# Adaptive-norm transformer block with four mixing branches and a feed-forward network

A Trainium2 kernel in raw Bass, and a series of changes to it. Each change is traced through the code, then its result is given.

The kernel normalises eight token tiles of `x`, modulates them with columns derived from `w_ada`, runs a convolution branch and three attention branches, mixes them through gates, and ends with a feed-forward network. SP issues the DMAs, PE does the matmuls and transposes, ACT takes roots, exponentials and the high parts of split operands, Pool forms many of the low parts and sums, and DVE does the remaining elementwise work. Operands of the large products are split into high and low parts, and `product` issues three matmuls accumulated in PSUM. All ordering between engines is by named counting semaphores, and `Order` counts same-engine dependencies on DVE, ACT and Pool. Buffers rotate by index, such as `ada_raw[n % 3]`, `lg[s]` and `sink_e[:, u % 4, :]`.

## The inputs

The reference program's inputs, by name, type and shape:

~~~text
x: float32 [1, 1024, 1024]
c: float32 [1, 1024]
w_ada: float32 [1, 1024, 6144]
b_ada: float32 [1, 6144]
norm_g: float32 [1, 4, 1024]
w_in: float32 [1, 1024, 6856]
conv_w: float32 [1, 3, 256]
fox_bias: float32 [1, 4]
swa_sinks: float32 [1, 4]
w_branch: float32 [1, 4, 256, 1024]
w_o: float32 [1, 1024, 1024]
w_gate: float32 [1, 1024, 2816]
w_up: float32 [1, 1024, 2816]
w_down: float32 [1, 2816, 1024]
~~~

## The kernel

This version passes the check below. Parts that the changes do not touch are left out, as marked.

~~~python
from contextlib import ExitStack, contextmanager
import concourse.bass as bass
from concourse import mybir
F32 = mybir.dt.float32
F32R = mybir.dt.float32r
BF16 = mybir.dt.bfloat16
ALU = mybir.AluOpType
ACT = mybir.ActivationFunctionType
P = 128
D = 1024
L = 1024
KT = D // P
TT = L // P
HALF = 512
HD = 64
HEADS = 4
BW = 256
BT = BW // P
FF = -(-8 * D // (3 * 256)) * 256
FT = FF // P
FG = FT // 2
TOPK = min(256, L // 4)
KB0 = TOPK // P
WINDOW = 128
EPS = 1e-6
BIG = 1e30
TAKEN = -3e38
VD, VF, VS, VWI, VFF = 0, 64, 320, 448, 452
VN = 456
T_IDX, T_CONV, T_FOX, T_SWA, T_AFS = 0, 3, 9, 13, 16
T_DSA = T_AFS + 3 * KT
T_GD = T_DSA + 3
T_WO = T_GD + KT
T_FFN = T_WO + KT
GT = (KT + BT) * P
FFN_AT = (0, 1, 3, 5)
FFN_AHEAD = ((1,), (2, 3), (4, 5), (6,))
U_FOX, U_SWA, U_DSA = 0, HEADS * TT, HEADS * TT + TT
O_FOX, O_SWA, O_DSA = 0, 2 * TT, 3 * TT
MIX0 = 1
class Order:
    def __init__(self, eng, sem):
        self.eng, self.sem, self.base, self.k = eng, sem, 0, 0
    def mark(self, ins):
        ins.then_inc(self.sem, 1)
        self.k += 1
    def wait(self):
        self.eng.wait_ge(self.sem, self.base + self.k)
    def then_wait(self, ins):
        self.mark(ins)
        self.wait()
    @contextmanager
    def loop(self, n, per):
        start = self.base + self.k
        with self.eng.Fori(0, n) as i:
            self.base, self.k = start + i * per, 0
            yield i
            assert self.k == per, (self.k, per)
        self.base, self.k = start + n * per, 0
def build(nc, x, w_z, w_v, w_gates, w_o, w_ffn, w_ada, cols, rows, per_head, consts, window_bias, distance, out):
    with ExitStack() as ctx:
        def sb(name, shape, dt=F32):
            return ctx.enter_context(nc.sbuf_tensor(name, shape, dt))
        def sem(name):
            return ctx.enter_context(nc.semaphore(name))
# ... lines 66 to 83 left out
        diag = sb("diag", [P, 2, P])
        top8 = sb("top8", [P, TT - KB0, 8])
        mx = sb("mx", [P, 2, 4])
        neg = sb("neg", [P, 2, 4])
        den = sb("den", [P, 4, 4])
        rec = sb("rec", [P, 2, 4])
        sink_e = sb("sink_e", [P, 4, 4])
        eps = sb("eps", [P, 1])
        lf = sb("lf", [P, 3, TT * HEADS])
        ps = ctx.enter_context(nc.psum_tensor("ps", [P, 8, HALF], F32))
        mix_dram = nc.dram_tensor("mix_dram", (P, KT, L), F32, kind="Internal").ap()
        ident, tri, upper, ones, minus = (const[:, i, :] for i in range(5))
        c_col, g0_col, g2_col = col_pack[:, 0:8], col_pack[:, 8:16], col_pack[:, 16:24]
# ... lines 97 to 123 left out
        act2 = [sig, prj]
        def y_hi(buf):
            return y_t[:, buf, 0]
        def y_lo(buf):
            return y_t[:, buf, 1]
        vw = y_t[:, :, :, :, :].rearrange("p a b c n -> p (a b c n)")
        vw_hi_flat, vw_lo_flat = vw[:, 0:KT * VN], vw[:, 4 * L:4 * L + KT * VN]
        vw_hi, vw_lo = (v.rearrange("p (k n) -> p k n", k=KT) for v in (vw_hi_flat, vw_lo_flat))
        vw_half = [slice(i * KT // 2 * VN, (i + 1) * KT // 2 * VN) for i in range(2)]
        s_pack = sem("s_pack")
        s_rows = sem("s_rows")
        s_xt = [sem(f"s_xt{t}") for t in range(TT)]
        s_x = sem("s_x")
        s_ada = [sem(f"s_ada{i}") for i in range(3)]
        s_ada_used = sem("s_ada_used")
# ... lines 139 to 208 left out
        def group_of(u):
            kind, b, h = units[u]
            if kind == "fox":
                return O_FOX + h // 2 * TT + b, h % 2 == 0, h % 2 == 1
            if kind == "swa":
                return O_SWA + b, True, True
            return O_DSA + b, h == 0, h == HEADS - 1
        def group_bank(u):
            return ps[:, 2 + group_of(u)[0] % 2, :]
        def group_turned(u, y):
            kind, b, h = units[u]
            src = group_bank(u)[:, BW:2 * BW].rearrange("p (c n) -> p c n", c=BT)
            q = slice(b * P, (b + 1) * P)
            if kind == "fox":
                return y[:, h // 2, q], src[:, 0]
            return y[:, :, q], src
        def window_cols(ap, b):
            v = ap.rearrange("p (h n) -> p h n", h=HEADS)
            return v[:, :, P:2 * P] if b == 0 else v
        def logits_ps(u):
            return ps[:, 4 + 2 * (u % 2):6 + 2 * (u % 2), :].rearrange("p a n -> p (a n)")
# ... lines 230 to 245 left out
        def w_slot(T):
            return T % 2
        def gate_tiles(T):
            return T_AFS <= T < T_DSA or T_GD <= T < T_WO
        def width(T):
            return GT if gate_tiles(T) else D
        branch_buf = {"A": 0, "F": 1, "S": 0, "D": 1}
        afs = [("A", T_AFS), ("F", T_AFS + KT), ("S", T_AFS + 2 * KT)]
        block = ctx.enter_context(nc.Block())
        @block.sync
        def _(sp):
            sp.dma_start(col_pack[:, :], cols).then_inc(s_pack, 16)
            sp.dma_start(head_pack[:, :], per_head).then_inc(s_pack, 16)
            sp.dma_start(const[:, :, :], consts).then_inc(s_pack, 16)
            def ada_load(n, chunk, k):
                if n >= 3:
                    sp.wait_ge(s_ada_used, n - 2)
                sp.dma_start(ada_raw[n % 3], w_ada[chunk, k]).then_inc(s_ada[n % 3], 16)
            def tile_load(T, src, i=0, step=0):
                if T >= 2:
                    sp.wait_ge(s_w_lo, T - 1 + i * step)
                sp.dma_start(raw[:, T % 2, 0:src.shape[-1]], src).then_inc(s_raw[T % 2], 16)
            def x_load(t):
                sp.dma_start(xs[:, t], x[t * P:(t + 1) * P, :]).then_inc(s_xt[t], 16)
            x_load(0)
            x_load(1)
            for chunk in range(2):
                for k in range(KT):
                    ada_load(chunk * KT + k, chunk, k)
                sp.dma_start(raw_v[:, vw_half[chunk]], w_v[:, vw_half[chunk]]).then_inc(s_rawv, 16)
            for t in range(2, TT):
                x_load(t)
            for T in range(T_AFS):
                tile_load(T, w_z[T])
                if T == T_CONV:
                    sp.wait_ge(s_h, 2 * TT)
                    sp.dma_start(region_d[:, :], window_bias).then_inc(s_table, 16)
            with sp.Fori(0, 3 * KT // 2) as i:
                for j in range(2):
# ... lines 285 to 287 left out
            for dt in range(KT):
                sp.wait_ge(s_mix, MIX0 + 2 * (2 * KT + dt + 1))
                sp.dma_start(mix_dram[:, dt, :], z[:, dt]).then_inc(s_spill, 16)
            sp.dma_start(region_d[:, :], distance).then_inc(s_table, 16)
            tile_load(T_DSA + 2, w_z[T_AFS + 2])
            for j in range(2):
                tile_load(T_GD + j, w_gates[3 * KT + j])
            sp.wait_ge(s_of, O_DSA + TT)
            sp.wait_ge(s_spill, 16 * KT)
            for dt in range(KT):
                sp.dma_start(z[:, dt], mix_dram[:, dt, :]).then_inc(s_refill, 16)
            for k in range(KT):
                for j in range(4):
                    ada_load(2 * KT + 4 * k + j, 2 + j, k)
                T = T_GD + 2 + k
                tile_load(T, w_gates[3 * KT + T - T_GD] if T < T_WO else w_o[T - T_WO])
            sp.wait_ge(s_ada_used, 6 * KT)
            for j in range(2):
                sp.dma_start(ada_raw[1 + j], rows[j:j + 1, :].partition_broadcast(P)).then_inc(s_rows, 16)
                sp.dma_start(g_row[j], rows[2 + j:3 + j, :].partition_broadcast(P)).then_inc(s_rows, 16)
            for dt in range(2, 4):
                tile_load(T_WO + dt, w_o[dt])
            sp.wait_ge(s_mod, 4)
            for t in range(TT):
                sp.dma_start(x1[:, t], x[t * P:(t + 1) * P, :]).then_inc(s_x, 16)
            for dt in range(4, KT):
                tile_load(T_WO + dt, w_o[dt])
# ... lines 315 to 317 left out
            for t in range(TT):
                sp.wait_ge(s_final, t + 1)
                sp.dma_start(out[t * P:(t + 1) * P, :], x1[:, t]).then_inc(s_out, 16)
            sp.wait_ge(s_out, 16 * TT)
        @block.tensor
        def _(pe):
            def product(o, a_hi, a_lo, m_hi, m_lo, first, last):
                pe.matmul(o, a_hi, m_hi, start=first, stop=False)
                pe.matmul(o, a_hi, m_lo, start=False, stop=False)
                return pe.matmul(o, a_lo, m_hi, start=False, stop=last)
            def tile_half(o, slot, half, k0=0, n=KT, m_hi=h_hi, m_lo=h_lo):
                for k in range(n):
                    w = slice((k0 + k) * P, (k0 + k + 1) * P)
                    c = slice(half * HALF, (half + 1) * HALF)
                    mm = product(o, w_t[:, slot, 0, w], w_t[:, slot, 1, w], m_hi[:, k, c], m_lo[:, k, c],
                                 k == 0, k == n - 1)
                return mm
            def turn_x(t):
                pe.wait_ge(s_norm, t + 1)
                if t >= 2:
                    pe.wait_ge(s_hval, 2 * (t - 1))
                for k in range(KT):
                    mm = pe.transpose(ps[:, 2 * (t % 2) + k // 4, (k % 4) * P:(k % 4 + 1) * P],
                                      xs[:, t, k * P:(k + 1) * P], ident)
                mm.then_inc(s_ht, 1)
            def norm_x1(t):
                pe.wait_ge(s_norm, TT + t + 1)
                pe.wait_ge(s_hval, 2 * (TT + t - 1))
                for k in range(KT):
                    mm = pe.matmul(ps[:, 2 * (t % 2) + k // 4, (k % 4) * P:(k % 4 + 1) * P],
                                   x1[:, t, k * P:(k + 1) * P], diag[:, t % 2, :], start=True, stop=True)
                mm.then_inc(s_ht, 1)
            pe.wait_ge(s_pack, 48)
            for t in range(2):
                turn_x(t)
            for c in range(2):
                pe.wait_ge(s_ada_used, (c + 1) * KT)
                for k in range(KT):
                    mm = pe.matmul(ps[:, 5, c * KT + k:c * KT + k + 1], ada_sum1[:, c, k * P:(k + 1) * P],
                                   ones[:, 0:1], start=True, stop=True)
            mm.then_inc(s_mod, 1)
            def token_major(t):
                pe.wait_ge(s_h, 2 * (t + 1))
                if t >= 2:
                    pe.wait_ge(s_vn, t - 1)
                c = slice(t * P, (t + 1) * P)
                for k in range(KT):
                    if t == 0 and k == KT // 2:
                        pe.wait_ge(s_vw_lo, 2)
                    mm = product(ps[:, 4 + t % 2, 0:VN], h_hi[:, k, c], h_lo[:, k, c], vw_hi[:, k, :],
                                 vw_lo[:, k, :], k == 0, k == KT - 1)
                mm.then_inc(s_v, 1)
            pe.wait_ge(s_vw_lo, 1)
            pe.wait_ge(s_mod, 2)
            for t in range(2, TT):
                turn_x(t)
                token_major(t - 2)
            token_major(TT - 2)
            token_major(TT - 1)
            def z_group(T0, n):
                for T in range(T0, T0 + n):
                    pe.wait_ge(s_w_lo, T + 1)
                    for half in range(2):
                        e = 2 * T + half
                        if e >= 2:
                            pe.wait_ge(s_zf, e - 1)
                        tile_half(ps[:, half, :], T % 2, half).then_inc(s_z, 1)
# ... lines 385 to 402 left out
            def forget_sums(h0):
                for j in range(2):
                    pe.wait_ge(s_fu, h0 + j + 1)
                    if h0 == 0:
                        pe.wait_ge(s_relu, r)
                    for c in range(2):
                        mm = pe.matmul(ps[:, 4 + 2 * j + c, :], minus, lg[j][:, c * HALF:(c + 1) * HALF],
                                       start=True, stop=True)
                    mm.then_inc(s_fp, 1)
# ... lines 412 to 465 left out
            def turn_out(u):
                g, _, last = group_of(u)
                if not last:
                    return
                pe.wait_ge(s_y_tok, g + 1)
                for c in range(1 if units[u][0] == "fox" else BT):
                    mm = pe.transpose(group_bank(u)[:, BW + c * P:BW + (c + 1) * P],
                                      y_tok[g % 2][:, c * P:(c + 1) * P], ident)
                mm.then_inc(s_turned, 1)
            def attention(u0, n):
                end = u0 + n
                logits(u0)
                logits(u0 + 1)
                for u in range(u0, end):
                    if u + 2 < end:
                        logits(u + 2)
                    turn(u)
                    if u - 2 >= u0:
                        turn_out(u - 2)
                    if u > u0:
                        values(u - 1)
                turn_out(end - 2)
                values(end - 1)
                turn_out(end - 1)
# ... lines 490 to 502 left out
            def gate_pairs(T0, buf):
                with pe.Fori(0, KT // 2) as i:
                    for j in range(2):
                        pe.wait_ge(s_w_lo, i * 2 + (T0 + j + 1))
                        for half in range(2):
                            pe.wait_ge(s_zf, i * 4 + (2 * (T0 + j) + half - 1))
                            slot = (T0 + j) % 2
                            tile_half(ps[:, half, :], slot, half)
                            tile_half(ps[:, 2 + half, :], slot, half, KT, BT, y_hi(buf), y_lo(buf)) \
                                .then_inc(s_z, 1)
# ... lines 513 to 538 left out
            def turn_o(t):
                if t >= 1:
                    pe.wait_ge(s_x1, t)
                for k in range(KT):
                    mm = pe.transpose(ps[:, 4 + k // 4, (k % 4) * P:(k % 4 + 1) * P],
                                      z[:, k, t * P:(t + 1) * P], ident)
                mm.then_inc(s_ot, 1)
# ... lines 546 to 574 left out
        def _(act):
            order = Order(act, act_order)
            def split_hi(T, i=0, step=0, n=None):
                act.wait_ge(s_raw[T % 2], 16 * (T // 2 + 1) + i * (8 * step))
                if T >= 2:
                    act.wait_ge(s_z, 2 * (T - 1) + i * (2 * step))
                n = n or width(T)
                act.activation(w_t[:, T % 2, 0, 0:n], raw[:, T % 2, 0:n], ACT.Copy).then_inc(s_w_hi, 1)
            def z_group(T0, n):
                for T in range(T0, T0 + n):
                    split_hi(T + 1)
                    for half in range(2):
# ... lines 587 to 595 left out
                        dst, scale = z_dest(T, half)
                        act.activation(dst, ps[:, half, :], ACT.Copy, scale=scale).then_inc(s_zf, 1)
            def h_hi_part(v):
                act.wait_ge(s_hval, v + 1)
                t, kh = (v // 2) % TT, v % 2
                act.activation(h_hi[:, 4 * kh:4 * kh + 4, t * P:(t + 1) * P],
                               h_tmp[:, kh * HALF:(kh + 1) * HALF].rearrange("p (k n) -> p k n", k=4),
                               ACT.Copy).then_inc(s_h_hi, 1)
            def square_sum(src, col, bank=6):
                order.then_wait(act.activation(ps[:, bank:bank + 2, :].rearrange("p a n -> p (a n)"), src, ACT.Square,
                                               accum_out=stat[:, col:col + 1]))
            def roots(c0, c1, s):
                act.activation(root[:, c0:c1], stat[:, c0:c1], ACT.Sqrt, scale=1.0 / D,
                               bias=eps[:, 0:1]).then_inc(s, 1)
            act.wait_ge(s_pack, 48)
            act.activation(silu_c[:, :], c_col, ACT.Silu).then_inc(s_silu, 1)
            act.wait_ge(s_mix, MIX0)
            def vw_hi_half(i):
                act.wait_ge(s_rawv, 16 * (i + 1))
                act.activation(vw_hi_flat[:, vw_half[i]], raw_v[:, vw_half[i]], ACT.Copy).then_inc(s_vw_hi, 1)
            def x_root(t):
                act.wait_ge(s_xt[t], 16)
                square_sum(xs[:, t], t)
                roots(t, t + 1, s_root)
            def v_out(t):
                act.wait_ge(s_v, t + 1)
                act.activation(vn[:, t, :], ps[:, 4 + t % 2, 0:VN], ACT.Copy).then_inc(s_vn, 1)
            x_root(0)
            x_root(1)
            vw_hi_half(0)
            vw_hi_half(1)
            x_root(2)
            for t in range(1, TT + 1):
                h_hi_part(2 * (t - 1))
                h_hi_part(2 * (t - 1) + 1)
                if t + 2 < TT:
                    x_root(t + 2)
                if t == 3:
                    split_hi(0)
                if t >= 3:
                    v_out(t - 3)
            v_out(TT - 2)
            v_out(TT - 1)
            act.wait_ge(s_fabs, 1)
            order.then_wait(act.activation(lf[:, 1, :], lf[:, 1, :], ACT.Exp, scale=-1.0))
            act.activation(lf[:, 1, :], lf[:, 1, :], ACT.Ln, bias=ones[:, 0:1]).then_inc(s_fln, 1)
            z_group(T_IDX, T_CONV - T_IDX)
# ... lines 643 to 652 left out
            for c in range(BT):
                act.wait_ge(s_conv, c + 1)
                act.activation(y_hi(0)[:, c], pt[c], ACT.Copy).then_inc(s_ya_hi, 1)
            z_group(T_FOX, T_SWA - T_FOX)
            def group_hi(u):
                g, _, last = group_of(u)
                if not last or units[u][0] == "swa":
                    return
                act.wait_ge(s_turned, g + 1)
                dst, src = group_turned(u, y_hi(1))
                act.activation(dst, src, ACT.Copy).then_inc(s_o_hi, 1)
            def exponentials(u):
                kind, b, h = units[u]
                g, first, _ = group_of(u)
                s = u % 2
                act.wait_ge(s_neg, u + 1)
                if first and g >= 4:
                    act.wait_ge(s_y_tok, g - 3)
                if kind == "swa":
                    w = window_cols(lg[s], b)
                    for hh in range(HEADS):
                        act.activation(w[:, hh], w[:, hh], ACT.Exp, bias=neg[:, s, hh:hh + 1],
                                       accum_out=den[:, g % 4, hh:hh + 1])
                    act.activation(sink_e[:, u % 4, :], sink_e[:, u % 4, :], ACT.Exp).then_inc(s_exp, 1)
                else:
                    w = lg[s][:, 0:(b + 1) * P]
                    col = h % 2 if kind == "fox" else h
                    act.activation(w, w, ACT.Exp, bias=neg[:, s, 0:1],
                                   accum_out=den[:, g % 4, col:col + 1]).then_inc(s_exp, 1)
            def attention(u0, n):
                end = u0 + n
                exponentials(u0)
                for u in range(u0, end):
                    kind, b, h = units[u]
                    if u + 1 < end:
                        exponentials(u + 1)
                    act.wait_ge(s_t, u + 1)
                    if u >= u0 + 2:
                        act.wait_ge(s_pv, u - 1)
                    bank = ps[:, 0:2, :].rearrange("p a n -> p (a n)")
                    if kind == "swa":
                        dst, src = window_cols(pt[u % 2], b), window_cols(bank, b)
                    else:
                        dst, src = pt[u % 2][:, 0:(b + 1) * P], bank[:, 0:(b + 1) * P]
                    act.activation(dst, src, ACT.Copy).then_inc(s_pt, 1)
                    if u >= u0 + 2:
                        group_hi(u - 2)
                group_hi(end - 2)
                group_hi(end - 1)
# ... lines 702 to 705 left out
            def gate_pairs(T0, m0):
                with act.Fori(0, KT // 2) as i:
                    for j in range(2):
                        T = T0 + j
                        split_hi(T + 1, i, 2, GT)
                        for half in range(2):
                            act.wait_ge(s_z, i * 4 + (2 * T + half + 1))
                            act.wait_ge(s_mix, i * 4 + (MIX0 + m0 + 2 * j + half))
                            act.activation(sig, ps[:, half, :], ACT.Sigmoid)
                            act.activation(prj, ps[:, 2 + half, :], ACT.Copy).then_inc(s_zf, 1)
# ... lines 716 to 727 left out
            def o_root(t):
                act.wait_ge(s_ot, t + 1)
                square_sum(ps[:, 4:6, :].rearrange("p a n -> p (a n)"), TT + t)
                roots(TT + t, TT + t + 1, s_oroot)
# ... lines 732 to 742 left out
            def ffn_group(i, last):
                def split(m):
                    T = T_FFN + m
# ... lines 746 to 753 left out
                for j in range(4):
# ... lines 755 to 758 left out
                    for half in range(2):
                        n = 2 * f + half
                        c = slice(half * HALF, (half + 1) * HALF)
                        if up:
                            act.wait_ge(s_a, i * 4 + (n + 1))
                            act.activation(y_hi(0)[:, f, c], act2[half], ACT.Copy).then_inc(s_a_hi, 1)
                        else:
                            act.wait_ge(s_z, i * 8 + (2 * (T_FFN + j) + half + 1))
# ... lines 767 to 777 left out
        def _(pool):
            order = Order(pool, pool_order)
            pool.memset(eps[:, :], EPS).then_inc(s_mix, 1)
            def split_lo(T, i=0, step=0, n=None):
                n = n or width(T)
                pool.wait_ge(s_w_hi, T + 1 + i * step)
                pool.tensor_tensor(w_t[:, T % 2, 1, 0:n], raw[:, T % 2, 0:n],
                                   w_t[:, T % 2, 0, 0:n].bitcast(F32), ALU.subtract).then_inc(s_w_lo, 1)
            def h_lo_part(v):
                pool.wait_ge(s_h_hi, v + 1)
                t, kh = (v // 2) % TT, v % 2
                at = (slice(None), slice(4 * kh, 4 * kh + 4), slice(t * P, (t + 1) * P))
                pool.tensor_tensor(h_lo[at], h_tmp[:, kh * HALF:(kh + 1) * HALF].rearrange("p (k n) -> p k n", k=4),
                                   h_hi[at].bitcast(F32), ALU.subtract).then_inc(s_h, 1)
            for i, part in enumerate(vw_half):
                pool.wait_ge(s_vw_hi, i + 1)
                pool.tensor_tensor(vw_lo_flat[:, part], raw_v[:, part], vw_hi_flat[:, part].bitcast(F32),
                                   ALU.subtract).then_inc(s_vw_lo, 1)
            for t in range(TT):
                h_lo_part(2 * t)
                h_lo_part(2 * t + 1)
                if t == 2:
                    split_lo(0)
            for T in range(1, T_AFS + 1):
                split_lo(T)
            def gate_pairs(T0, first):
                with order.loop(KT // 2, 0 if first else 4) as i:
                    for j in range(2):
                        T = T0 + j
                        split_lo(T + 1, i, 2, GT)
                        for half in range(2):
                            c = slice(half * HALF, (half + 1) * HALF)
                            pool.wait_ge(s_zf, i * 4 + (2 * T + half + 1))
                            mix = z[:, i * 2 + j, c]
                            if first:
                                pool.tensor_tensor(mix, sig, prj, ALU.mult).then_inc(s_mix, 1)
                            else:
                                order.then_wait(pool.tensor_tensor(sig, sig, prj, ALU.mult))
                                pool.tensor_tensor(mix, mix, sig, ALU.add).then_inc(s_mix, 1)
            gate_pairs(T_AFS, True)
            pool.wait_ge(s_ys_hi, 1)
            pool.tensor_tensor(y_lo(0), y_s, y_hi(0).bitcast(F32), ALU.subtract).then_inc(s_ys, 1)
            pool.wait_ge(s_mix, MIX0 + 2 * KT)
            gate_pairs(T_AFS + KT, False)
            pool.wait_ge(s_mix, MIX0 + 4 * KT)
            gate_pairs(T_AFS + 2 * KT, False)
            for T in range(T_DSA + 1, T_GD + 1):
                split_lo(T)
            pool.wait_ge(s_refill, 16 * KT)
            gate_pairs(T_GD, False)
            for T in range(T_WO + 1, T_FFN + 1):
                split_lo(T)
            for v in range(2 * TT, 4 * TT):
                h_lo_part(v)
            pool.wait_ge(s_ot, TT)
            for q in range(4):
                pool.memset(region_a[:, q * 2 * L:(q + 1) * 2 * L], 0.0).then_inc(s_yf, 1)
            def ffn_group(i, last):
                def split(m):
                    T = T_FFN + m
                    pool.wait_ge(s_w_hi, i * 6 + (T + 1))
                    if m in (2, 4):
                        hi, lo = y_hi(1)[:, m // 2 - 1, :], y_lo(1)[:, m // 2 - 1, :]
                    else:
                        slot = (T_FFN + {0: 0, 1: 1, 3: 2, 5: 3, 6: 4}[m]) % 2
                        hi, lo = w_t[:, slot, 0, 0:D], w_t[:, slot, 1, 0:D]
                    pool.tensor_tensor(lo, raw[:, T % 2, 0:D], hi.bitcast(F32), ALU.subtract).then_inc(s_w_lo, 1)
                for j in range(4):
                    for m in FFN_AHEAD[j]:
                        if m < 6 or not last:
                            split(m)
                    for half in range(2) if j in (1, 3) else ():
                        f = j // 2
                        c = slice(half * HALF, (half + 1) * HALF)
                        pool.wait_ge(s_a_hi, i * 4 + (2 * f + half + 1))
                        pool.tensor_tensor(y_lo(0)[:, f, c], act2[half], y_hi(0)[:, f, c].bitcast(F32),
                                           ALU.subtract).then_inc(s_a_lo, 1)
            with pool.Fori(0, FG - 1) as i:
                ffn_group(i, False)
            ffn_group(FG - 1, True)
            for t in range(TT):
                pool.wait_ge(s_y_norm, t + 1)
                pool.tensor_tensor(x1[:, t], x1[:, t], z[:, t], ALU.add).then_inc(s_final, 1)
        @block.vector
        def _(dve):
# ... lines 863 to 866 left out
            def ada(n, k, dst):
                dve.wait_ge(s_ada[n % 3], 16 * (n // 3 + 1))
                src, s = ada_raw[n % 3], silu_c[:, k:k + 1]
                if k == 0:
                    ins = dve.tensor_scalar(dst, src, s, None, ALU.mult)
                else:
                    dve.wait_ge(s_ada_used, n - (0 if n < 2 * KT else 3))
                    ins = dve.scalar_tensor_tensor(dst, src, s, dst, ALU.mult, ALU.add)
                ins.then_inc(s_ada_used, 1)
            def normed_x(t):
                dve.wait_ge(s_root, t + 1)
                order.then_wait(dve.reciprocal(rstd[:, t:t + 1], root[:, t:t + 1]))
                dve.tensor_scalar(xs[:, t], xs[:, t], rstd[:, t:t + 1], None, ALU.mult).then_inc(s_norm, 1)
            dve.wait_ge(s_silu, 1)
            for k in range(KT):
                ada(k, k, ada_sum1[:, 0])
            normed_x(0)
            normed_x(1)
            for k in range(KT):
                ada(KT + k, k, ada_sum1[:, 1])
            def mod_columns(at, i, g):
                dve.tensor_tensor(mod_col[:, i, :], at[:, 0:KT], bias_col[i], ALU.add)
                order.then_wait(dve.tensor_tensor(mod_col[:, i + 1, :], at[:, KT:2 * KT], bias_col[i + 1], ALU.add))
                return dve.scalar_tensor_tensor(mod_col[:, i + 1, :], mod_col[:, i + 1, :], 1.0, g, ALU.add, ALU.mult)
            dve.wait_ge(s_mod, 1)
            mod_columns(ps[:, 5, :], 0, g0_col).then_inc(s_mod, 1)
            dve.wait_ge(s_mod, 2)
            def make_diag(t, col):
                if t >= 2:
                    dve.wait_ge(s_ht, TT + t - 1)
                dve.tensor_scalar(diag[:, t % 2, :], ident, rstd[:, col:col + 1], None, ALU.mult) \
                   .then_inc(s_norm, 1)
            def h_values(count, i):
                dve.wait_ge(s_ht, count + 1)
                for kh in range(2):
                    v = 2 * count + kh
                    if v >= 2:
                        dve.wait_ge(s_h, v - 1)
                    for k in range(4):
                        kk = 4 * kh + k
                        ins = dve.tensor_scalar(h_tmp[:, kk * P:(kk + 1) * P],
                                                ps[:, 2 * (count % 2) + kh, k * P:(k + 1) * P],
                                                mod_col[:, i + 1, kk:kk + 1], mod_col[:, i, kk:kk + 1],
                                                ALU.mult, ALU.add)
                    ins.then_inc(s_hval, 1)
            for t in range(TT):
                h_values(t, 0)
                if t + 2 < TT:
                    normed_x(t + 2)
            dve.wait_ge(s_vn, TT)
            f3, fa, fe = (lf[:, i, :].rearrange("p (t h) -> p t h", t=TT) for i in (0, 1, 2))
            order.then_wait(dve.tensor_tensor(f3, vn[:, :, VFF:VFF + HEADS],
                                              fox_b.unsqueeze(1).broadcast_to((P, TT, HEADS)), ALU.add))
            dve.scalar_tensor_tensor(lf[:, 1, :], lf[:, 0, :], -1.0, lf[:, 0, :], ALU.mult, ALU.max) \
               .then_inc(s_fabs, 1)
            dve.wait_ge(s_fln, 1)
            order.then_wait(dve.scalar_tensor_tensor(lf[:, 2, :], lf[:, 0, :], 0.0, lf[:, 1, :], ALU.min,
                                                     ALU.subtract))
            r = 0
# ... lines 926 to 940 left out
            for c in range(BT):
                dve.wait_ge(s_zf, 2 * (T_CONV + 2 * c + 2))
                dve.tensor_tensor(conv_z[:, 2:L + 2], z[:, 2 * c], z[:, 2 * c + 1], ALU.mult).then_inc(s_prod, 1)
                dve.wait_ge(s_prod, c + 1)
                order.wait()
                order.then_wait(dve.tensor_scalar(pt[c], conv_z[:, 0:L], conv_w[:, c, 0:1], None, ALU.mult))
                for k in (1, 2):
                    order.then_wait(dve.scalar_tensor_tensor(pt[c], conv_z[:, k:L + k], conv_w[:, c, k:k + 1],
                                                             pt[c], ALU.mult, ALU.add))
            for c in range(BT):
                dve.wait_ge(s_zf, 2 * (T_CONV + 5 + c))
                dve.tensor_tensor(pt[c], pt[c], z[:, 2 * c], ALU.mult).then_inc(s_conv, 1)
            for c in range(BT):
                dve.wait_ge(s_conv, c + 1)
                dve.wait_ge(s_ya_hi, c + 1)
                dve.tensor_tensor(y_lo(0)[:, c], pt[c], y_hi(0)[:, c].bitcast(F32), ALU.subtract).then_inc(s_ya, 1)
            def top_k(blocks):
                order.wait()
                with dve.Fori(0, TOPK // 8):
                    for n, b in enumerate(blocks):
                        dve.max(top8[:, n, :], sc_at[b])
                    dve.drain()
                    for n, b in enumerate(blocks):
                        dve.match_replace(sc_at[b], top8[:, n, :], sc_at[b], TAKEN)
                    dve.drain()
                for b in blocks:
                    order.mark(dve.tensor_scalar(sc_at[b], sc_at[b], TAKEN / 2, -BIG, ALU.is_gt, ALU.mult))
            def forget_sums(h0):
                for j in range(2):
                    spread = lg[j].rearrange("p (t n) -> p t n", t=TT)
                    dve.tensor_tensor(spread, upper.unsqueeze(1).broadcast_to((P, TT, P)),
                                      fe[:, :, h0 + j:h0 + j + 1].broadcast_to((P, TT, P)), ALU.mult) \
                       .then_inc(s_fu, 1)
                for j in range(2):
                    dve.wait_ge(s_fp, h0 + j + 1)
                    for b in range(TT):
                        src = ps[:, 4 + 2 * j + b // 4, (b % 4) * P:(b % 4 + 1) * P]
                        dst = forget[:, j, b * P:(b + 1) * P]
                        if b == 0:
                            ins = dve.tensor_copy(dst, src)
                        else:
                            ins = dve.tensor_scalar(dst, src, forget[:, j, b * P - 1:b * P], None, ALU.add)
                        if b < TT - 1:
                            order.then_wait(ins)
                    ins.then_inc(s_forget, 1)
                dve.wait_ge(s_forget, h0 + 2)
            def dsa_bias(u):
                _, b, h = units[u]
                n = (b + 1) * P
                slope = 2.0 ** -(HEADS + 1 + h)
                dist = region_d[:, L - n:L]
                if b < KB0:
                    order.mark(dve.tensor_scalar(spare[:, 0:n], dist, slope, None, ALU.mult))
                else:
                    order.mark(dve.scalar_tensor_tensor(spare[:, 0:n], dist, slope, sc_at[b], ALU.mult, ALU.add))
            def group_norm(u):
                kind, b, h = units[u]
                g, _, last = group_of(u)
                if not last:
                    return
                nh = 2 if kind == "fox" else HEADS
                dve.wait_ge(s_pv, u + 1)
                d, r = den[:, g % 4, 0:nh], rec[:, g % 2, 0:nh]
                if kind == "swa":
                    order.then_wait(dve.tensor_tensor(d, d, sink_e[:, u % 4, :], ALU.add))
                order.then_wait(dve.reciprocal(r, d))
                if g >= 2:
                    dve.wait_ge(s_turned, g - 1)
                dve.tensor_tensor(y_tok[g % 2][:, 0:nh * HD].rearrange("p (h d) -> p h d", h=nh),
                                  group_bank(u)[:, 0:nh * HD].rearrange("p (h d) -> p h d", h=nh),
                                  r.unsqueeze(2).broadcast_to((P, nh, HD)), ALU.mult).then_inc(s_y_tok, 1)
            def group_lo(u):
                kind, b, h = units[u]
# ... lines 1014 to 1020 left out
                else:
                    dve.wait_ge(s_o_hi, (g if kind == "fox" else g - TT) + 1)
                    dst, src = group_turned(u, y_lo(1))
                    hi, _ = group_turned(u, y_hi(1))
                    dve.tensor_tensor(dst, src, hi.bitcast(F32), ALU.subtract).then_inc(s_of, 1)
            def biased(u):
                kind, b, h = units[u]
# ... lines 1028 to 1032 left out
                if kind == "swa":
# ... lines 1034 to 1036 left out
                            window_cols(region_d[:, :], b)[:, hh], 1.0, TAKEN, ALU.add, ALU.max,
                            mx[:, s, hh:hh + 1])
                    ins.then_inc(s_lg, 1)
                    dve.wait_ge(s_lg, u + 1)
                    order.then_wait(dve.tensor_tensor(mx[:, s, :], mx[:, s, :], sinks, ALU.max))
                    order.then_wait(dve.tensor_scalar(neg[:, s, :], mx[:, s, :], -1.0, None, ALU.mult))
                    dve.tensor_tensor(sink_e[:, u % 4, :], sinks, neg[:, s, :], ALU.add).then_inc(s_neg, 1)
                    return
                if kind == "dsa":
                    order.wait()
                bias = spare[:, 0:w] if kind == "dsa" else forget[:, h % 2, 0:w]
                dve.tensor_tensor_reduce(lg[s][:, 0:w], o[:, 0:w], bias, 1.0, TAKEN, ALU.add, ALU.max,
                                         mx[:, s, 0:1]).then_inc(s_lg, 1)
                dve.wait_ge(s_lg, u + 1)
                dve.tensor_scalar(neg[:, s, 0:1], mx[:, s, 0:1], -1.0, None, ALU.mult).then_inc(s_neg, 1)
            def attention(u0, n):
                end = u0 + n
                dsa = units[u0][0] == "dsa"
                if dsa:
                    dsa_bias(u0)
                biased(u0)
                for u in range(u0, end):
                    if u + 1 < end:
                        if dsa:
                            dsa_bias(u + 1)
                        biased(u + 1)
                    if u >= u0 + 2:
                        group_norm(u - 2)
                    if u >= u0 + 3:
                        group_lo(u - 3)
                group_norm(end - 2)
                group_lo(end - 3)
                group_norm(end - 1)
                group_lo(end - 2)
                group_lo(end - 1)
            forget_sums(0)
            attention(U_FOX, 2 * TT)
            dve.wait_ge(s_t, 2 * TT)
            forget_sums(2)
            attention(U_FOX + 2 * TT, 2 * TT)
            dve.wait_ge(s_table, 16)
            attention(U_SWA, TT)
            top_k(range(KB0, TT))
            order.wait()
            dve.wait_ge(s_table, 32)
            attention(U_DSA, HEADS * TT)
            for k in range(KT):
                for j in range(4):
                    ada(2 * KT + 4 * k + j, k, ada_sum2[:, j])
            for dt in range(KT):
                dve.wait_ge(s_mix_hi, dt + 1)
                dve.tensor_tensor(h_lo[:, dt], z[:, dt], h_hi[:, dt].bitcast(F32), ALU.subtract).then_inc(s_mix_lo, 1)
            dve.wait_ge(s_rows, 64)
            dve.wait_ge(s_mod, 3)
            for j in range(2):
                sums = ps[:, 4 + 2 * j:6 + 2 * j, :].rearrange("p a n -> p (a n)")
                order.then_wait(dve.tensor_tensor(ada_raw[1 + j], sums, ada_raw[1 + j], ALU.add))
                order.mark(dve.tensor_tensor(g_row[j], ada_raw[1 + j], g_row[j], ALU.mult))
            mod_columns(ps[:, 3, :], 2, g2_col).then_inc(s_mod, 1)
# ... lines 1096 to 1098 left out
            for t in range(TT + 1):
                if t < TT:
                    dve.wait_ge(s_oroot, t + 1)
                    c = TT + t
                    order.then_wait(dve.reciprocal(rstd[:, c:c + 1], root[:, c:c + 1]))
                    order.then_wait(dve.scalar_tensor_tensor(o, o, rstd[:, c:c + 1], g_row[0], ALU.mult, ALU.mult))
                    dve.tensor_tensor(x1[:, t], o, x1[:, t], ALU.add).then_inc(s_x1, 1)
                if t >= 1:
                    h_values(TT + t - 1, 2)
                if t < TT:
                    dve.wait_ge(s_root, TT + t + 1)
                    c = 2 * TT + t
                    order.then_wait(dve.reciprocal(rstd[:, c:c + 1], root[:, c:c + 1]))
                    make_diag(t, c)
            dve.wait_ge(s_yf, 4)
            def y_norm(t):
                dve.wait_ge(s_yroot, t + 1)
                order.then_wait(dve.reciprocal(rstd[:, t:t + 1], root[:, t:t + 1]))
                dve.scalar_tensor_tensor(z[:, t], z[:, t], rstd[:, t:t + 1], g_row[1], ALU.mult, ALU.mult) \
                   .then_inc(s_y_norm, 1)
# ... lines 1119 to 1148 left out
def kernel(x, c, w_ada, b_ada, norm_g, w_in, conv_w, fox_bias, swa_sinks, w_branch, w_o, w_gate, w_up, w_down):
# ... lines 1150 to 1160 left out
    def span(a, n=P):
        return list(range(a, a + n))
    def tile(w, columns):
        return w[:, columns].reshape(-1, P, len(columns)).transpose(1, 0, 2).reshape(P, -1)
# ... lines 1165 to 1187 left out
    def column(v):
        return v.reshape(KT, P).T
# ... lines 1190 to 1201 left out
    for name, a in feeds.items():
        a = np.ascontiguousarray(a)
        arrays[f"in_{name}"] = a
        args[name] = nc.dram_tensor(f"in_{name}", a.shape, mybir.dt.from_np(a.dtype), kind="ExternalInput").ap()
    args["out"] = nc.dram_tensor("out", (L, D), F32, kind="ExternalOutput").ap()
# ... lines 1207 to 1210 left out
~~~

## The check

Each version is built for the chip and then run in the instruction-level simulator with its race detector on. The run must end, and the outputs must be finite and agree with the reference within bounds. A version can fail by a data race (a PSUM bank conflict among them), a semaphore race, a deadlock, NaN or inf, wrong values, a read of memory that it has not written, or a refusal by the build. The simulator fills memory that was never written with NaN and refuses most reads of bytes that still belong to an earlier tile.

## Change 1, to the kernel above

~~~diff
--- before.py
+++ after.py
@@ -350,8 +350,8 @@
             pe.wait_ge(s_pack, 48)
             for t in range(2):
                 turn_x(t)
+            pe.wait_ge(s_ada_used, 2 * KT)
             for c in range(2):
-                pe.wait_ge(s_ada_used, (c + 1) * KT)
                 for k in range(KT):
                     mm = pe.matmul(ps[:, 5, c * KT + k:c * KT + k + 1], ada_sum1[:, c, k * P:(k + 1) * P],
                                    ones[:, 0:1], start=True, stop=True)
~~~

The change replaces PE's two per-chunk waits on `s_ada_used` with one wait for `2 * KT`, placed before the matmuls on `ada_sum1`. Two things are to be checked: whether `s_ada_used` can reach `2 * KT` without anything that PE issues after this wait, and whether that count means that both chunks of `ada_sum1` are final when the matmuls read them.

DVE raises `s_ada_used` once per `ada` call: eight calls for chunk 0, `normed_x(0)`, `normed_x(1)`, then eight for chunk 1. On the way it waits on `s_silu`, `s_root` 1 and 2, `s_ada` and its own counts. ACT raises `s_silu` and those roots after `s_pack`, Pool's `eps` memset on `s_mix`, and `s_xt[0]` and `s_xt[1]`. SP's `ada_load(15)` waits for `s_ada_used` 13. PE feeds none of these; DVE's first wait on `s_mod` stands after both loops. `turn_x(0)` and `turn_x(1)` ahead of the new wait need `s_norm` 1 and 2, which DVE raises between the loops. The count reaches 16.

`ada(k, k, ada_sum1[:, 0])` makes counts 1 to 8 and `ada(KT + k, k, ada_sum1[:, 1])` makes 9 to 16. Calls from `n` = 16 on write `ada_sum2`. A count of 16 therefore means all eight terms are in both chunks. Chunk 0's matmuls start later than they did, but `s_mod` is raised only by the last of the sixteen either way.

Verdict: it passes the check.

Result: the version passed the check.

## Change 2, to the kernel above

~~~diff
--- before.py
+++ after.py
@@ -870,7 +870,7 @@
                 if k == 0:
                     ins = dve.tensor_scalar(dst, src, s, None, ALU.mult)
                 else:
-                    dve.wait_ge(s_ada_used, n - (0 if n < 2 * KT else 3))
+                    dve.wait_ge(s_ada_used, n - (1 if n < 2 * KT else 3))
                     ins = dve.scalar_tensor_tensor(dst, src, s, dst, ALU.mult, ALU.add)
                 ins.then_inc(s_ada_used, 1)
             def normed_x(t):
@@ -879,11 +879,10 @@
                 dve.tensor_scalar(xs[:, t], xs[:, t], rstd[:, t:t + 1], None, ALU.mult).then_inc(s_norm, 1)
             dve.wait_ge(s_silu, 1)
             for k in range(KT):
-                ada(k, k, ada_sum1[:, 0])
-            normed_x(0)
-            normed_x(1)
-            for k in range(KT):
-                ada(KT + k, k, ada_sum1[:, 1])
+                for chunk in range(2):
+                    ada(2 * k + chunk, k, ada_sum1[:, chunk])
+                if k in (2, 4):
+                    normed_x(k // 2 - 1)
             def mod_columns(at, i, g):
                 dve.tensor_tensor(mod_col[:, i, :], at[:, 0:KT], bias_col[i], ALU.add)
                 order.then_wait(dve.tensor_tensor(mod_col[:, i + 1, :], at[:, KT:2 * KT], bias_col[i + 1], ALU.add))
~~~

The change makes DVE alternate the two chunks of `ada_sum1`, calls `normed_x(0)` and `normed_x(1)` inside that loop, and loosens the `s_ada_used` wait in `ada` by one. Two things are to be checked: whether `ada_raw[n % 3]` holds the block of `w_ada` that `ada(n, ...)` accumulates, and whether PE's wait for `(c + 1) * KT` means that `ada_sum1[:, c]` is final.

SP still issues `ada_load(chunk * KT + k, chunk, k)`, so slot `n % 3` receives `w_ada[0, n]` for `n` below 8 and `w_ada[1, n - 8]` after. DVE now calls `ada(2 * k + chunk, k, ada_sum1[:, chunk])`. Its second call, with `n` = 1, multiplies `w_ada[0, 1]` by `silu_c[:, 0]` into chunk 1. The blocks do not match and the sums are wrong, but that shows only when the outputs are compared.

For `c` = 0 PE waits for `s_ada_used` 8. Eight increments are now `n` = 0 to 7, which is `k` = 0 to 3 of both chunks, so `ada_sum1[:, 0]` has four of its eight terms. `turn_x(1)` ahead of this wait needs `s_norm` 2 from `normed_x(1)`, issued at `k` = 4 behind `ada(8)` and `ada(9)`. That carries PE past those two calls and no further.

`ada(10, 5, ada_sum1[:, 0])` waits for its block on `s_ada` and for `s_ada_used` 9, not for PE, and rewrites `ada_sum1[:, 0]`; `n` = 12 and 14 follow. Nothing orders PE's `c` = 0 matmuls after them, so PE reads what DVE is writing: a data race, met before any comparison.

Verdict: it fails with a data race.

Result: the version failed with a data race.

~~~text
RaceCondition: Single-core race (core 0)
READ(region_c) without proper synchronization with prior op WRITE(region_c) which is DVE instruction #17, but this READ is only synchronized with DVE instructions through #16.
Prior Instruction I-6401 : DVE TensorScalarPtr wait:S[s_ada_used]>=9 out=[dt.float32@region_c_set:[[2048, 128], [1, 1024]]] in=[dt.float32@region_b_set+1024:[[8192, 128], [1, 1024]], dt.float32@silu_c_set+5:[[8, 128], [1, 1]], dt.float32@region_c_set:[[2048, 128], [1, 1024]]] op0=AluOpType.mult reverse0=False op1=AluOpType.add reverse1=False apply_transpose=False is_tensor_scalar_addr=False is_scalar_tensor_tensor=True is_tensor_tensor_scan=False negate_second_output=False  update:S[s_ada_used]++1
[cut]
~~~

## Change 3, to the kernel above

~~~diff
--- before.py
+++ after.py
@@ -362,8 +362,6 @@
                     pe.wait_ge(s_vn, t - 1)
                 c = slice(t * P, (t + 1) * P)
                 for k in range(KT):
-                    if t == 0 and k == KT // 2:
-                        pe.wait_ge(s_vw_lo, 2)
                     mm = product(ps[:, 4 + t % 2, 0:VN], h_hi[:, k, c], h_lo[:, k, c], vw_hi[:, k, :],
                                  vw_lo[:, k, :], k == 0, k == KT - 1)
                 mm.then_inc(s_v, 1)
~~~

The change removes PE's wait for `s_vw_lo` to reach 2 halfway through `token_major(0)`. Two things are to be checked: whether PE's remaining waits order its reads of the second half of `vw_hi` and `vw_lo` after their writes, and whether an `s_h` increment from `h_lo_part` implies that Pool's earlier writes of `vw_lo_flat` have completed.

`token_major(0)` begins with `pe.wait_ge(s_h, 2 * (t + 1))`, which is a wait for 2. Pool raises `s_h` in `h_lo_part`, and the first two increments come from `h_lo_part(0)` and `h_lo_part(1)`. In Pool's program both stand after the loop over `vw_half`, so both subtracts into `vw_lo_flat` are issued first. The second subtract is issued only after Pool's wait for `s_vw_hi` 2, so ACT's copies of both halves into `vw_hi_flat` are complete before it.

It remains whether completion follows issue here. The Trainium skill (GPSIMD Engine Reference) says that a Pool instruction completes when all eight cores are done, and that a core starts its next instruction only when it has finished its share of the current one. When `h_lo_part(1)` completes, every core has finished its share of both subtracts. A count of 2 on `s_h` thus implies that `vw_hi` and `vw_lo` are written in full. The removed wait asked for nothing more, and PE still reads both halves after their writes.

Verdict: it passes the check.

Result: the version passed the check.

## Change 4, on top of change 1

~~~diff
--- before.py
+++ after.py
@@ -127,9 +127,8 @@
         def y_lo(buf):
             return y_t[:, buf, 1]
         vw = y_t[:, :, :, :, :].rearrange("p a b c n -> p (a b c n)")
-        vw_hi_flat, vw_lo_flat = vw[:, 0:KT * VN], vw[:, 4 * L:4 * L + KT * VN]
-        vw_hi, vw_lo = (v.rearrange("p (k n) -> p k n", k=KT) for v in (vw_hi_flat, vw_lo_flat))
-        vw_half = [slice(i * KT // 2 * VN, (i + 1) * KT // 2 * VN) for i in range(2)]
+        vw_hi = vw[:, 0:KT * VN].rearrange("p (k n) -> p k n", k=KT)
+        vw_lo = vw[:, 4 * L:4 * L + KT * VN].rearrange("p (k n) -> p k n", k=KT)
         s_pack = sem("s_pack")
         s_rows = sem("s_rows")
         s_xt = [sem(f"s_xt{t}") for t in range(TT)]
@@ -257,6 +256,7 @@
             sp.dma_start(col_pack[:, :], cols).then_inc(s_pack, 16)
             sp.dma_start(head_pack[:, :], per_head).then_inc(s_pack, 16)
             sp.dma_start(const[:, :, :], consts).then_inc(s_pack, 16)
+            sp.dma_start(raw_v, w_v).then_inc(s_rawv, 16)
             def ada_load(n, chunk, k):
                 if n >= 3:
                     sp.wait_ge(s_ada_used, n - 2)
@@ -269,10 +269,9 @@
                 sp.dma_start(xs[:, t], x[t * P:(t + 1) * P, :]).then_inc(s_xt[t], 16)
             x_load(0)
             x_load(1)
-            for chunk in range(2):
-                for k in range(KT):
-                    ada_load(chunk * KT + k, chunk, k)
-                sp.dma_start(raw_v[:, vw_half[chunk]], w_v[:, vw_half[chunk]]).then_inc(s_rawv, 16)
+            for k in range(KT):
+                for chunk in range(2):
+                    ada_load(2 * k + chunk, chunk, k)
             for t in range(2, TT):
                 x_load(t)
             for T in range(T_AFS):
@@ -362,8 +361,6 @@
                     pe.wait_ge(s_vn, t - 1)
                 c = slice(t * P, (t + 1) * P)
                 for k in range(KT):
-                    if t == 0 and k == KT // 2:
-                        pe.wait_ge(s_vw_lo, 2)
                     mm = product(ps[:, 4 + t % 2, 0:VN], h_hi[:, k, c], h_lo[:, k, c], vw_hi[:, k, :],
                                  vw_lo[:, k, :], k == 0, k == KT - 1)
                 mm.then_inc(s_v, 1)
@@ -609,27 +606,20 @@
                                bias=eps[:, 0:1]).then_inc(s, 1)
             act.wait_ge(s_pack, 48)
             act.activation(silu_c[:, :], c_col, ACT.Silu).then_inc(s_silu, 1)
+            act.wait_ge(s_rawv, 16)
+            act.activation(vw_hi, raw_v.rearrange("p (k n) -> p k n", k=KT), ACT.Copy).then_inc(s_vw_hi, 1)
             act.wait_ge(s_mix, MIX0)
-            def vw_hi_half(i):
-                act.wait_ge(s_rawv, 16 * (i + 1))
-                act.activation(vw_hi_flat[:, vw_half[i]], raw_v[:, vw_half[i]], ACT.Copy).then_inc(s_vw_hi, 1)
-            def x_root(t):
-                act.wait_ge(s_xt[t], 16)
-                square_sum(xs[:, t], t)
-                roots(t, t + 1, s_root)
             def v_out(t):
                 act.wait_ge(s_v, t + 1)
                 act.activation(vn[:, t, :], ps[:, 4 + t % 2, 0:VN], ACT.Copy).then_inc(s_vn, 1)
-            x_root(0)
-            x_root(1)
-            vw_hi_half(0)
-            vw_hi_half(1)
-            x_root(2)
-            for t in range(1, TT + 1):
-                h_hi_part(2 * (t - 1))
-                h_hi_part(2 * (t - 1) + 1)
-                if t + 2 < TT:
-                    x_root(t + 2)
+            for t in range(TT + 1):
+                if t < TT:
+                    act.wait_ge(s_xt[t], 16)
+                    square_sum(xs[:, t], t)
+                    roots(t, t + 1, s_root)
+                if t >= 1:
+                    h_hi_part(2 * (t - 1))
+                    h_hi_part(2 * (t - 1) + 1)
                 if t == 3:
                     split_hi(0)
                 if t >= 3:
@@ -789,10 +779,9 @@
                 at = (slice(None), slice(4 * kh, 4 * kh + 4), slice(t * P, (t + 1) * P))
                 pool.tensor_tensor(h_lo[at], h_tmp[:, kh * HALF:(kh + 1) * HALF].rearrange("p (k n) -> p k n", k=4),
                                    h_hi[at].bitcast(F32), ALU.subtract).then_inc(s_h, 1)
-            for i, part in enumerate(vw_half):
-                pool.wait_ge(s_vw_hi, i + 1)
-                pool.tensor_tensor(vw_lo_flat[:, part], raw_v[:, part], vw_hi_flat[:, part].bitcast(F32),
-                                   ALU.subtract).then_inc(s_vw_lo, 1)
+            pool.wait_ge(s_vw_hi, 1)
+            pool.tensor_tensor(vw_lo, raw_v.rearrange("p (k n) -> p k n", k=KT), vw_hi.bitcast(F32),
+                               ALU.subtract).then_inc(s_vw_lo, 1)
             for t in range(TT):
                 h_lo_part(2 * t)
                 h_lo_part(2 * t + 1)
@@ -870,7 +859,7 @@
                 if k == 0:
                     ins = dve.tensor_scalar(dst, src, s, None, ALU.mult)
                 else:
-                    dve.wait_ge(s_ada_used, n - (0 if n < 2 * KT else 3))
+                    dve.wait_ge(s_ada_used, n - (1 if n < 2 * KT else 3))
                     ins = dve.scalar_tensor_tensor(dst, src, s, dst, ALU.mult, ALU.add)
                 ins.then_inc(s_ada_used, 1)
             def normed_x(t):
@@ -879,11 +868,10 @@
                 dve.tensor_scalar(xs[:, t], xs[:, t], rstd[:, t:t + 1], None, ALU.mult).then_inc(s_norm, 1)
             dve.wait_ge(s_silu, 1)
             for k in range(KT):
-                ada(k, k, ada_sum1[:, 0])
-            normed_x(0)
-            normed_x(1)
-            for k in range(KT):
-                ada(KT + k, k, ada_sum1[:, 1])
+                for chunk in range(2):
+                    ada(2 * k + chunk, k, ada_sum1[:, chunk])
+                if k in (2, 4):
+                    normed_x(k // 2 - 1)
             def mod_columns(at, i, g):
                 dve.tensor_tensor(mod_col[:, i, :], at[:, 0:KT], bias_col[i], ALU.add)
                 order.then_wait(dve.tensor_tensor(mod_col[:, i + 1, :], at[:, KT:2 * KT], bias_col[i + 1], ALU.add))
~~~

The change loads and splits `raw_v` whole, interleaves the two chunks of `w_ada` in both the loads and `ada`, and folds ACT's `x_root` calls into its token loop. Two things are to be checked: whether the `s_ada_used` wait for `n - 1` covers the previous write of the same `ada_sum1` chunk, and whether ACT's new order lets every `s_root` and `s_hval` wait be met.

With `n = 2 * k + chunk`, the previous write of a chunk is `ada(n - 2, ...)`. A count of `n - 1` means `ada(0)` to `ada(n - 2)` are complete; `ada(n - 1)` may still run, but it writes the other chunk. SP's `ada_load(2 * k + chunk, chunk, k)` uses the same `n`, so each slot holds the right block, and PE's wait for 16 covers both chunks.

ACT's iteration `t` makes root `t`, then waits for `s_hval` up to `2t`. Roots 0 and 1 precede the first such wait, and they are all that `normed_x(0)` and `normed_x(1)` need. Later, `normed_x(t + 2)` needs root `t + 2`; before it ACT needs `s_hval` `2t + 2`, which `h_values(t)` raises just before that call. `h_values(t)` itself needs `s_h` `2t`, which ACT's iteration `t` feeds through Pool, and `turn_x(t)`, which needs `normed_x(t)` and `s_hval` `2t - 2`. `v_out(t - 2)` stands between, and needs `token_major(t - 2)`, which PE issues after `turn_x(t)` and which needs `s_h` `2t - 2`, fed by `h_values(t - 2)`. Every wait looks backwards.

The whole load gives `s_rawv` 16, and `s_vw_hi` and `s_vw_lo` rise once each, against waits for 16, 1 and 1.

Verdict: it passes the check.

Result: the version passed the check.

## Change 5, on top of change 4

~~~diff
--- before.py
+++ after.py
@@ -265,15 +265,11 @@
                 if T >= 2:
                     sp.wait_ge(s_w_lo, T - 1 + i * step)
                 sp.dma_start(raw[:, T % 2, 0:src.shape[-1]], src).then_inc(s_raw[T % 2], 16)
-            def x_load(t):
-                sp.dma_start(xs[:, t], x[t * P:(t + 1) * P, :]).then_inc(s_xt[t], 16)
-            x_load(0)
-            x_load(1)
             for k in range(KT):
                 for chunk in range(2):
                     ada_load(2 * k + chunk, chunk, k)
-            for t in range(2, TT):
-                x_load(t)
+            for t in range(TT):
+                sp.dma_start(xs[:, t], x[t * P:(t + 1) * P, :]).then_inc(s_xt[t], 16)
             for T in range(T_AFS):
                 tile_load(T, w_z[T])
                 if T == T_CONV:
@@ -347,8 +343,6 @@
                                    x1[:, t, k * P:(k + 1) * P], diag[:, t % 2, :], start=True, stop=True)
                 mm.then_inc(s_ht, 1)
             pe.wait_ge(s_pack, 48)
-            for t in range(2):
-                turn_x(t)
             pe.wait_ge(s_ada_used, 2 * KT)
             for c in range(2):
                 for k in range(KT):
@@ -364,6 +358,8 @@
                     mm = product(ps[:, 4 + t % 2, 0:VN], h_hi[:, k, c], h_lo[:, k, c], vw_hi[:, k, :],
                                  vw_lo[:, k, :], k == 0, k == KT - 1)
                 mm.then_inc(s_v, 1)
+            for t in range(2):
+                turn_x(t)
             pe.wait_ge(s_vw_lo, 1)
             pe.wait_ge(s_mod, 2)
             for t in range(2, TT):
@@ -862,16 +858,10 @@
                     dve.wait_ge(s_ada_used, n - (1 if n < 2 * KT else 3))
                     ins = dve.scalar_tensor_tensor(dst, src, s, dst, ALU.mult, ALU.add)
                 ins.then_inc(s_ada_used, 1)
-            def normed_x(t):
-                dve.wait_ge(s_root, t + 1)
-                order.then_wait(dve.reciprocal(rstd[:, t:t + 1], root[:, t:t + 1]))
-                dve.tensor_scalar(xs[:, t], xs[:, t], rstd[:, t:t + 1], None, ALU.mult).then_inc(s_norm, 1)
             dve.wait_ge(s_silu, 1)
             for k in range(KT):
                 for chunk in range(2):
                     ada(2 * k + chunk, k, ada_sum1[:, chunk])
-                if k in (2, 4):
-                    normed_x(k // 2 - 1)
             def mod_columns(at, i, g):
                 dve.tensor_tensor(mod_col[:, i, :], at[:, 0:KT], bias_col[i], ALU.add)
                 order.then_wait(dve.tensor_tensor(mod_col[:, i + 1, :], at[:, KT:2 * KT], bias_col[i + 1], ALU.add))
@@ -879,6 +869,10 @@
             dve.wait_ge(s_mod, 1)
             mod_columns(ps[:, 5, :], 0, g0_col).then_inc(s_mod, 1)
             dve.wait_ge(s_mod, 2)
+            def normed_x(t):
+                dve.wait_ge(s_root, t + 1)
+                order.then_wait(dve.reciprocal(rstd[:, t:t + 1], root[:, t:t + 1]))
+                dve.tensor_scalar(xs[:, t], xs[:, t], rstd[:, t:t + 1], None, ALU.mult).then_inc(s_norm, 1)
             def make_diag(t, col):
                 if t >= 2:
                     dve.wait_ge(s_ht, TT + t - 1)
@@ -897,6 +891,8 @@
                                                 mod_col[:, i + 1, kk:kk + 1], mod_col[:, i, kk:kk + 1],
                                                 ALU.mult, ALU.add)
                     ins.then_inc(s_hval, 1)
+            normed_x(0)
+            normed_x(1)
             for t in range(TT):
                 h_values(t, 0)
                 if t + 2 < TT:
@@ -953,6 +949,7 @@
                     dve.drain()
                 for b in blocks:
                     order.mark(dve.tensor_scalar(sc_at[b], sc_at[b], TAKEN / 2, -BIG, ALU.is_gt, ALU.mult))
+            top_k(range(KB0, KB0 + 2))
             def forget_sums(h0):
                 for j in range(2):
                     spread = lg[j].rearrange("p (t n) -> p t n", t=TT)
@@ -1028,7 +1025,7 @@
                     dve.wait_ge(s_lg, u + 1)
                     order.then_wait(dve.tensor_tensor(mx[:, s, :], mx[:, s, :], sinks, ALU.max))
                     order.then_wait(dve.tensor_scalar(neg[:, s, :], mx[:, s, :], -1.0, None, ALU.mult))
-                    dve.tensor_tensor(sink_e[:, u % 4, :], sinks, neg[:, s, :], ALU.add).then_inc(s_neg, 1)
+                    dve.tensor_tensor(sink_e[:, s, :], sinks, neg[:, s, :], ALU.add).then_inc(s_neg, 1)
                     return
                 if kind == "dsa":
                     order.wait()
@@ -1064,7 +1061,7 @@
             attention(U_FOX + 2 * TT, 2 * TT)
             dve.wait_ge(s_table, 16)
             attention(U_SWA, TT)
-            top_k(range(KB0, TT))
+            top_k(range(KB0 + 2, TT))
             order.wait()
             dve.wait_ge(s_table, 32)
             attention(U_DSA, HEADS * TT)
~~~

The change moves the `x` loads, `turn_x` and `normed_x` later, runs `top_k` for two blocks before `forget_sums`, and indexes DVE's `sink_e` write by `s`. Two things are to be checked: whether the `sink_e` slot that `biased` writes is the one `exponentials` and `group_norm` use, and whether `sc_at` for the early blocks is final at `top_k` and kept until `dsa_bias`.

`U_SWA` is `HEADS * TT` = 32, so the window units are 32 to 39. `neg` has two slots, and `exponentials` reads `neg[:, s, ...]` with `s = u % 2`, so `s` in `biased` is 0 or 1. DVE now writes `sink_e[:, s, :]`, while ACT's in-place Exp and `group_norm` still use `sink_e[:, u % 4, :]`. Units 32 and 33 agree on slots 0 and 1. For unit 34 DVE writes slot 0 and raises `s_neg` to 35; ACT passes its wait and reads slot 2. DVE's line fills only slots 0 and 1, and the Exp reads slot 2 before it writes it, so the read is of unwritten memory.

The same line has `biased(34)` overwrite slot 0 before `group_norm(32)` adds it, giving a wrong denominator, seen only on comparison.

The two `top_k` calls take blocks 2 and 3, then 4 to 7, and the `order.wait()` ahead of `attention(U_DSA)` covers the marks of both. `dsa_bias` runs there, behind `attention(U_SWA)`, so the unwritten slot is met first.

Verdict: it reads memory that it has not written, or goes out of bounds.

Result: the version read memory that it had not written, or went out of bounds.

~~~text
RuntimeError: Attempt to read data for sbuf tensor sink_e (id: 30) accessed memory that's uninitialized
~~~
